# A change to a kernel

A Trainium2 kernel in raw Bass. Each change is traced through the code before it is run; then its result is given, and at the end why.

## The inputs

From the reference program:

~~~python
D_MODEL = 1024
BATCH = 1
SEQ = 256
DEPTH = 2
CHUNK = 64
N_A_LAYERS = DEPTH // 2
N_B_LAYERS = DEPTH - N_A_LAYERS
A_HEADS = 8
A_HEAD_K = 128
A_HEAD_V = 128
A_QK_WIDTH = A_HEADS * A_HEAD_K
A_V_WIDTH = A_HEADS * A_HEAD_V
A_CONV = 4
A_CONV_WIDTH = 2 * A_QK_WIDTH + A_V_WIDTH
A_IN_WIDTH = 2 * A_QK_WIDTH + 2 * A_V_WIDTH + 2 * A_HEADS
B_HEADS = 16
B_HEAD_DIM = 64
B_WIDTH = B_HEADS * B_HEAD_DIM
LEFT_CHUNKS = 8
BAND = (LEFT_CHUNKS + 1) * CHUNK
REL_CLIP = 256
FFN_DIM = 2816
FFN_CONV = 3
EPS = 1e-6
NEG_INF = -1e30
DEPTH_2 = 1
CTX_LEN = 256
GRID_W = 64
RET_HEADS = 4
RET_DK = 128
RET_DV = 128
RET_CHUNK = 128
RET_W = RET_HEADS * RET_DV
RET_SCALE = RET_DK ** -0.5
ATT_HEADS = 8
ATT_KV_HEADS = 2
ATT_GROUP = ATT_HEADS // ATT_KV_HEADS
ATT_HD = 64
ATT_W = ATT_HEADS * ATT_HD
ATT_SCALE = ATT_HD ** -0.5
Q_BLOCK = 128
MIX_W = RET_W + ATT_W
D_FF = 4 * D_MODEL
ROPE_BASE = 10000.0
RQ_OFF = 0
RK_OFF = RQ_OFF + RET_HEADS * RET_DK
RG_OFF = RV_OFF + RET_W
def setup_inputs(seed=0):
    out = dict(first_inputs(seed))
    for name, value in second_inputs(seed + 1).items():
        if name != "x":
            out[name + "_2"] = value
    return out
def setup_inputs(seed=0):
    import zlib
    import numpy as np
    out = dict(_drawn_inputs(seed))
    spreads = {}
    factors = {'a_out_norm': 4.377,
     'kv_norm': 8.0,
     'b_norm': 8.0,
     'b_rel_bias': 4.945,
     'f_norm': 2.922,
     'f_conv_b': 5.925,
     'final_norm': 2.784,
     'norm1_g_2': 8.0,
     'norm2_g_2': 8.0,
     'ret_gn_g_2': 8.0,
     'q_norm_g_2': 8.0,
     'k_norm_g_2': 8.0,
     'final_norm_g_2': 2.738}
    for name, (base, spread) in spreads.items():
        noise = np.random.default_rng([zlib.crc32(name.encode()), seed]).standard_normal(out[name].shape)
        drawn = base * np.exp(spread * noise) if base else spread * noise
        out[name] = jnp.asarray(drawn.astype(out[name].dtype))
    for name, factor in factors.items():
        out[name] = (out[name] * factor).astype(out[name].dtype)
    return out
~~~

## The kernel

This version passes the check below. Parts that the changes do not touch are left out, as marked.

~~~python
from contextlib import ExitStack, contextmanager
import numpy as np
import concourse.bass as bass
from concourse import mybir
F32 = mybir.dt.float32
F32R = mybir.dt.float32r
ALU = mybir.AluOpType
ACT = mybir.ActivationFunctionType
AX = mybir.AxisListType.X
P = 128
SEQ = 256
TT = SEQ // P
D = 1024
# ... lines 14 to 21 left out
F_TILES = FF // P
F_TAPS = 3
# ... lines 24 to 29 left out
SPLIT = 4
BLOCKS = {}
# ... lines 32 to 35 left out
    BLOCKS[_name] = (_n, _count)
# ... lines 37 to 52 left out
BANK = {}
_e = 0
for _name, (_b, _count) in BLOCKS.items():
    BANK[_name] = _e
# ... lines 57 to 67 left out
COLS = {}
# ... lines 69 to 75 left out
CONSTS = {}
# ... lines 77 to 79 left out
    CONSTS[_name] = (_c, _count)
    _c += _count
N_CONSTS = _c
# ... lines 83 to 113 left out
AUX = 4
# ... lines 115 to 125 left out
class Steps:
    def __init__(self, eng, sem):
        self.eng, self.sem, self.n, self.base = eng, sem, 0, 0
    def put(self, ins):
        ins.then_inc(self.sem, 1)
        self.n += 1
        return self.n
    def wait(self, n):
        self.eng.wait_ge(self.sem, self.base + n)
    def do(self, ins):
        self.wait(self.put(ins))
# ... lines 137 to 168 left out
def build(nc, a, out):
    with ExitStack() as ctx:
        def sb(name, shape, dt=F32, where=ctx):
            return where.enter_context(nc.sbuf_tensor(name, shape, dt))
        def sem(name):
            return ctx.enter_context(nc.semaphore(name))
# ... lines 175 to 182 left out
        cst = sb("cst", [P, N_CONSTS])
        rows_a = sb("rows_a", [P, 152])
        stage = sb("stage", [P, 2, 2, SEQ])
        cv = sb("cv", [P, 2, 2, SEQ])
        gate1 = sb("gate1", [P, D])
        gate2 = sb("gate2", [P, D])
# ... lines 189 to 200 left out
        q4 = sb("q4", [P, 2, TT])
# ... lines 202 to 241 left out
        with ExitStack() as s:
            tok = sb("tok", [P, TT, QKV_TILES, HK], where=s)
            feat = sb("feat", [P, QKV_TILES, SEQ], where=s)
            T_ = sb("T_", [P, 16, P], where=s)
            MT = sb("MT", [P, 16, P], where=s)
            U_ = sb("U_", [P, 16, P], where=s)
            AT = sb("AT", [P, 16, P], where=s)
            zs = sb("zs", [P, TT, D], where=s)
            sm = sb("sm", [P, 24, 24], where=s)
            r32 = sb("r32", [P, 3, 32], where=s)
            modw = sb("modw", [P, MOD_RING, D], where=s)
            b8 = sb("b8", [P, 3, 16, 8], where=s)
        a8, t8, d8 = b8[:, 0], b8[:, 1], b8[:, 2]
# ... lines 255 to 261 stand in the diff
            aH = sb("aH", [P, SPLIT, SEQ], F32R, where=s)
            aL = sb("aL", [P, SPLIT, SEQ], F32R, where=s)
            rows_f = sb("rows_f", [P, D], where=s)
        with ExitStack() as s:
# ... lines 266 to 275 left out
        ps = [ctx.enter_context(nc.psum_tensor(f"ps{b}", [P, 512], F32)) for b in range(8)]
# ... lines 277 to 292 left out
        bank_free = sem("bank_free")
        unstaged = sem("unstaged")
        silu_done = sem("silu_done")
# ... lines 296 to 302 left out
        turned = sem("turned")
# ... lines 304 to 319 left out
        dve_s = sem("dve_s")
# ... lines 321 to 324 left out
        cond_ready = sem("cond_ready")
        cond_in = sem("cond_in")
# ... lines 327 to 332 left out
        g_act = sem("g_act")
        g_dve = sem("g_dve")
        g_sum = sem("g_sum")
# ... lines 336 to 340 left out
        sel_pool = sem("sel_pool")
        a8_pool = sem("a8_pool")
        a8_dve = sem("a8_dve")
        sel_pe = sem("sel_pe")
# ... lines 345 to 351 stand in the diff
        exp_act = sem("exp_act")
        kq_pe = sem("kq_pe")
        m_dve = sem("m_dve")
        at_dve = sem("at_dve")
        mt_pe = sem("mt_pe")
        mt_act = sem("mt_act")
        kk_pe = sem("kk_pe")
# ... lines 359 to 409 left out
        def U(name):
            return 2 * BLOCKS[name][0]
# ... lines 412 to 423 left out
        K_ = {n: cst[:, o:o + c] for n, (o, c) in CONSTS.items()}
        ident = K_["ident"]
# ... lines 426 to 487 left out
        def _(pe):
            mm = nc.tensor.matmul
# ... lines 490 to 493 left out
            def bank(name, i, j):
                e = BANK[name] + j
                if not (isinstance(i, int) and e < 4):
                    pe.wait_ge(bank_free, i * 4 + (e - 3))
# ... lines 498 to 501 left out
            def row_scale(name):
                e = r_order.index(name)
                pe.wait_ge(bank_free, BANK[name])
                pe.wait_ge(r_dve, 2 * e + 2)
                mm(ps[(BANK[name] + 3) % 4][:, 0:SEQ], K_["ones"], rdiag[:], start=True, stop=True).then_inc(r_pe, 1)
# ... lines 507 to 616 left out
            def turn_pair(b, bank):
                for k in (2 * b, 2 * b + 1):
                    for t in range(TT):
                        o = (k % 2) * SEQ + t * P
                        tr = nc.tensor.transpose(ps[bank][:, o:o + P], h[:, t, k * P:(k + 1) * P], ident)
                tr.then_inc(turned, 1)
            def turn_added(name, j):
                for b in {0: (), 1: (0,), 2: (1,), 3: (2, 3)}[j]:
                    pe.wait_ge(unstaged, STAGED[name] + b + 1)
                    turn_pair(b, AUX + b)
            def turn_rows(n, rows=xn, first=AUX):
                for t in range(TT):
                    pe.wait_ge(xn_done, 2 * NORMED[n] + t + 1)
                    for k in range(KD):
                        o = (k % 2) * SEQ + t * P
                        tr = nc.tensor.transpose(ps[first + k // 2][:, o:o + P], rows[:, t, k * P:(k + 1) * P], ident)
                        if t == 1 and k % 2:
                            tr.then_inc(turned, 1)
            def ready(n):
# ... lines 636 to 644 stand in the diff
                    o = (8 * t + n) * 32
                    last = mm(ps[0][:, o:o + 32], tok[:, t, n], K_["ones"][:, 0:32], start=True, stop=True)
                last.then_inc(q_ss, 1)
            def to_tok(q):
                if q < 4:
                    pe.wait_ge(mt_act, q + 1)
                f0, t = TOK_HEAD[q]
                for f in range(4):
                    tr = nc.tensor.transpose(ps[TOK_BANK[q]][:, f * P:(f + 1) * P],
# ... lines 654 to 665 stand in the diff
                        last = mm(ps[AUX + g][:, x * P:(x + 1) * P], feat[:, 8 + h0 + x, t * P:(t + 1) * P],
                                  feat[:, f0 + h0 + x, t * P:(t + 1) * P], start=True, stop=True)
                    return last
                def small_rows():
# ... lines 670 to 672 left out
                    for k in range(7, 0, -1):
                        o = (k - 1) % 4 * P
                        last = mm(ps[AUX + (k - 1) // 4][:, o:o + P], sel[:, k - 1], a8.rearrange("p x j -> p (x j)"),
                                  start=True, stop=True)
                        if k in (5, 1):
                            last.then_inc(sel_pe, 1)
                def z(j):
                    token_block(bank("z", 0, j), 0, U("z") + 2 * j, X)
                def turns_of(groups):
# ... lines 682 to 700 stand in the diff
                pe.wait_ge(exp_act, 4)
                pe.wait_ge(tok_act, 4)
                for g in range(4):
                    products(g, 0).then_inc(kq_pe, 1)
            def turn(g, bank):
                for x in range(4):
                    tr = nc.tensor.transpose(ps[bank][:, x * P:(x + 1) * P], T_[:, 4 * g + x], ident)
                return tr
            def delta_pe():
                for e, l in enumerate(LEVELS):
                    final = l == LEVELS[-1]
                    for g in range(4):
# ... lines 713 to 715 left out
                        for x in range(4 * g, 4 * g + 4):
                            o = ps[AUX + g][:, (x % 4) * P:(x % 4 + 1) * P]
# ... lines 718 to 722 left out
                    for g in range(4):
                        if e == 0 and g == 0:
                            pe.wait_ge(bank_free, BANK["z"] + 4)
# ... lines 726 to 752 left out
                heads(4, lambda n: feat[:, 8 + n, P:2 * P], lambda n: T_[:, n], lambda hb: pe.wait_ge(scan_act, 3 + hb))
                pe.wait_ge(q_eps, 1)
                heads(0, lambda n: feat[:, n, P:2 * P], lambda n: T_[:, n])
                heads(6, lambda n: U_[:, 8 + n], lambda n: T_[:, 8 + n], lambda hb: pe.wait_ge(scan_dve, 1 + hb))
                heads(4, lambda n: AT[:, 8 + n], lambda n: P_[:, 8 + n], lambda hb: pe.wait_ge(scan_act, 7 + hb))
# ... lines 758 to 781 left out
            def band_scores(i):
                pe.wait_ge(bank_free, BANK["q"] + i // 2 + 1)
# ... lines 784 to 799 left out
            def band_y(i):
                pe.wait_ge(bank_free, BANK["v"] + i // 2 + 1)
# ... lines 802 to 835 left out
            def ret_turn(part):
                pe.wait_ge(y_rows, part + 1)
                pe.wait_ge(m_od, 3 + part)
# ... lines 839 to 843 left out
            def win_pe(X, C):
# ... lines 845 to 854 left out
                def wide(banks, u, x, free=None):
                    g, w = (u - 2) % 4, weights(u, 2)
                    for t in range(TT):
                        if free:
                            pe.wait_ge(bank_free, bw + free + t)
# ... lines 860 to 865 left out
                def states():
                    pe.wait_ge(m_ck, 4)
                    pe.wait_ge(bank_free, bw + 12)
# ... lines 869 to 943 left out
                pe.wait_ge(bank_free, bw)
# ... lines 945 to 986 left out
                pe.wait_ge(bank_free, bw + 14)
# ... lines 988 to 996 left out
                pe.wait_ge(bank_free, bw + 15)
# ... lines 998 to 1012 left out
                pe.wait_ge(bank_free, bw + 16)
# ... lines 1014 to 1048 left out
            def context_turned():
                pe.wait_ge(bank_free, BANK["win"])
# ... lines 1051 to 1073 left out
        def _(act):
            st = Steps(act, act_s)
            fn = nc.scalar.activation
            def hi(i, per, c):
                if isinstance(i, int) and c >= UNITS:
                    return
                act.wait_ge(unit_in[c % RAW], i * (16 * per // RAW) + 16 * (c // RAW + 1))
                if not (isinstance(i, int) and c < SPLIT):
                    act.wait_ge(unit_done, i * per + (c - SPLIT + 1))
                fn(slot(wH, c), raw[:, c % RAW], ACT.Copy).then_inc(hi_done, 1)
# ... lines 1084 to 1086 left out
            def blocks(name, evacuate, after=None):
                def body(i, j):
                    act.wait_ge(unit_done, i * 8 + (U(name) + 2 * j + 2))
                    evacuate(i, j, ps[(BANK[name] + j) % 4]).then_inc(bank_free, 1)
# ... lines 1091 to 1094 left out
            def turned_pair(n, turn, b, bank, gain, oH):
                act.wait_ge(x_ready, READY[n])
                act.wait_ge(turned, 4 * TURN[turn] + b + 1)
# ... lines 1098 to 1100 left out
            def added(name, n, gain, after=None):
                def part(j):
# ... lines 1103 to 1108 left out
                for j in range(4):
# ... lines 1110 to 1116 left out
                    fn(stage[:, (STAGED[name] + j) % 2].rearrange("p a b -> p (a b)"), ps[(BANK[name] + j) % 4][:],
                       ACT.Copy).then_inc(bank_free, 1)
# ... lines 1119 to 1125 left out
            def projected(name):
# ... lines 1127 to 1130 left out
                for j in range(4):
                    if j < 3:
                        act.wait_ge(unit_done, U(name) + OUT_DONE[j])
                        act.wait_ge(unstaged, STAGED[name] + j - 1)
                        fn(stage[:, (STAGED[name] + j) % 2].rearrange("p a b -> p (a b)"), ps[(BANK[name] + j) % 4][:],
                           ACT.Copy).then_inc(bank_free, 1)
                    else:
# ... lines 1138 to 1140 left out
                        squares_to(slice(768, D), ssq, (0,)).then_inc(sq_done, 2)
                    ahead(0, U(name) + 2 * j)
            def staging(name, func=ACT.Copy, after=None, before=None, before_last=None, unrolled=False):
                def body(i, j):
# ... lines 1145 to 1151 left out
                    fn(stage[:, n % 2].rearrange("p a b -> p (a b)"), b[:], func).then_inc(bank_free, 1)
# ... lines 1153 to 1167 left out
            def first_tiles(name):
                def parts():
                    made(name, SPLIT - 1)
                    for m in range(SPLIT):
                        fn(aH[:, m], act_a[:, m], ACT.Copy).then_inc(a_hi, 1)
                return parts
            def down(name, count, context=None):
                def part(i, j):
                    m = j + SPLIT
                    act.wait_ge(unit_done, i * 4 + (U(name) + j + 1))
                    fn(aH[:, m % SPLIT], act_a[:, one(i * 4 + m)].rearrange("p a n -> p (a n)"),
                       ACT.Copy).then_inc(a_hi, 1)
# ... lines 1180 to 1197 left out
            def scaled(n, turn, gain, bias, oH, xv=xv, banks=(4, 5, 6, 7)):
                if READY[n]:
                    act.wait_ge(x_ready, READY[n])
                if n in GAINED:
                    for b in range(4):
                        act.wait_ge(turned, 4 * TURN[turn] + b + 1)
# ... lines 1204 to 1208 left out
                for b in range(4):
                    if b < 2:
                        act.wait_ge(turned, 4 * TURN[turn] + b + 1)
# ... lines 1212 to 1217 left out
                    fn(oH[:, 2 * b:2 * b + 2], xv[:, 2 * b:2 * b + 2], ACT.Copy).then_inc(x_hi, 1)
# ... lines 1219 to 1222 left out
            def gates_act(part):
                if part == 0:
                    act.wait_ge(consts_in, 32)
                    act.wait_ge(g_dve, 1)
                    ba = sm[:, 12:14, 0:16]
                    fn(sm[:, 2, 0:16].rearrange("p (t n) -> p t n", t=TT), ba[:, :, 0:8], ACT.Exp, scale=-1.0)
                    fn(sm[:, 14, 0:8], rows_a[:, 128:136], ACT.Exp)
                    fn(sm[:, 15, 0:8], rows_a[:, 144:152], ACT.Exp).then_inc(g_act, 1)
                    act.wait_ge(g_dve, 2)
                    fn(sm[:, 4, 0:16], sm[:, 3, 0:16], ACT.Exp).then_inc(g_act, 1)
                else:
                    act.wait_ge(g_dve, 3)
                    fn(sm[:, 6], sm[:, 5], ACT.Ln).then_inc(g_act, 1)
            def query_squares():
                act.wait_ge(silu_done, 4)
                fn(q_sq_rows, feat[:, 0:8].rearrange("p h (t n) -> p h t n", t=TT), ACT.Square).then_inc(q_sq, 1)
            def tok_rows(q):
# ... lines 1240 to 1286 stand in the diff
                    for g in range(4):
                        act.wait_ge(u_pe, 4 * e + g + 1)
                        cp(U_[:, 4 * g:4 * g + 4].rearrange("p a b -> p (a b)"), ps[g][:]).then_inc(u_act, 1)
                def banks(first, bank, o):
# ... lines 1291 to 1300 left out
                banks(3, 6, lambda n: T_[:, n:n + 4])
# ... lines 1302 to 1327 left out
            def values_and_band():
                def v_rows(j):
# ... lines 1330 to 1333 left out
                    last.then_inc(bank_free, 1)
                act.wait_ge(rstd_done, STAT["kv"] + 1)
                act.wait_ge(bank_free, BANK["v"])
# ... lines 1337 to 1351 left out
            def win_act():
# ... lines 1353 to 1360 left out
                def out(bank, o):
                    cp(o, ps[bank][:]).then_inc(bank_free, 1)
                def out2(bank, o):
                    cp(o, ps[bank][:].rearrange("p (t n) -> p t n", t=TT)).then_inc(bank_free, 1)
# ... lines 1365 to 1389 left out
                junk = rope[:].rearrange("p t (n c) -> p (t n) c", c=P)
# ... lines 1391 to 1405 left out
                def ret_hi(part):
                    act.wait_ge(y_pe, RET_Y + part + 1)
                    n = DECAYS[2 * part]
                    cp(zH[:, n:n + 2].rearrange("p a b -> p (a b)"), ps[2 + part][:]).then_inc(y_hi, 1)
# ... lines 1410 to 1453 left out
                for d in range(2):
                    act.wait_ge(m_state, d + 1)
                    cp(s_fb[:, d].rearrange("p a b -> p (a b)"), ps[1 + d][:], scale=HK ** -0.5).then_inc(m_sact, 1)
# ... lines 1457 to 1499 left out
                act.wait_ge(bank_free, bw + WIN_FILLS)
                fn(sg[:], sg[:], ACT.Silu).then_inc(sg_act, 1)
# ... lines 1502 to 1505 left out
            act.dma_start(cst[:, 0:P], a["consts"][:, 0:P]).then_inc(ident_in, 16)
# ... lines 1507 to 1510 left out
            hi(0, 0, 0)
            act.wait_ge(cols_in, 16)
            scaled("a", "a", lambda k: col("a_norm", k), no, xH)
            hi(0, 0, 1)
            hi(0, 0, 2)
            hi(0, 0, 3)
            act.wait_ge(early_in, 16)
            st.put(fn(baH[:], baw[:], ACT.Copy))
            def silu_a(i, j):
# ... lines 1520 to 1531 stand in the diff
                act.wait_ge(unit_done, U("qkv") + 2 * j + 2)
                if j >= 2:
                    act.wait_ge(silu_done, j - 1)
                for f in range(2):
                    w = COLS["a_conv"][0] + (A_TAPS - 1) * QKV_TILES + 2 * j + f
                    fn(cv[:, j % 2, f], b[:, f * SEQ:(f + 1) * SEQ], ACT.Copy, scale=cols[:, w:w + 1]).then_inc(tap_done, 1)
                if j >= 2:
                    act.wait_ge(unstaged, j - 1)
                cp(stage[:, j % 2].rearrange("p a b -> p (a b)"), b[:]).then_inc(bank_free, 1)
# ... lines 1541 to 1555 stand in the diff
            def ffn(l):
                up, down_ = f"up{l}", f"down{l}"
                if l == 1:
                    act.wait_ge(late_in, 64)
                    squares("ctx", ctx_in, xvc[:].rearrange("p (t k) n -> p t (k n)", t=TT))
                wname, si = f"f_conv{l}", 12 + 22 * l
                def silu(i, j):
                    act.wait_ge(unstaged, i * 4 + (STAGED[up] + j + 1))
                    o = cv[:, (STAGED[up] + j) % 2, 0]
                    fn(o, o, ACT.Silu).then_inc(silu_done, 1)
                def body(i, j):
                    ahead(i, U(up) + 2 * j)
                    n, m = STAGED[up] + j, i * 4 + j
                    act.wait_ge(bank_free, i * 4 + (BANK[up] + j + 1))
                    if not (isinstance(i, int) and j < 2):
                        act.wait_ge(prod_done, i * 4 + (PRODS[down_] + j - 1))
                    for f in range(2):
                        c = m + f * F_TILES
                        fn(cv[:, n % 2, f], stage[:, n % 2, f], ACT.Identity,
                           scale=cols[:, one(COLS[wname][0] + (F_TAPS - 1) * 2 * F_TILES + c)],
# ... lines 1576 to 1583 left out
            def part(c):
# ... lines 1585 to 1633 left out
            fn(hf[:, 0], hf[:, 0], ACT.Identity, scale=rstd[:, 0:1]).then_inc(fin_act, 1)
            act.wait_ge(fin_pool, 2)
            act.wait_ge(rstd_done, STAT["fin"] + 2)
            fn(hf[:, 1, 0:512], hf[:, 1, 0:512], ACT.Identity, scale=rstd[:, 1:2]).then_inc(fin_act, 1)
# ... lines 1638 to 1640 left out
        def _(pool):
# ... lines 1642 to 1667 left out
            pool.dma_start(cst[:, P:], a["consts"][:, P:]).then_inc(consts_in, 16)
            for x, o in (("c_2", gate1), ("c_ctx_2", gate2)):
                pool.dma_start(o[:], a[x].partition_broadcast(P).rearrange("p a n -> p (a n)")).then_inc(cond_in, 16)
            def wide(x, n):
                return x.unsqueeze(2).broadcast_to([x.shape[0], x.shape[1], n])
            def four_of(x):
                return x.unsqueeze(1).broadcast_to([x.shape[0], 4, x.shape[1]])
            ptt = nc.gpsimd.tensor_tensor
            beta, ke = sm[:, 0, 0:16], sm[:, 19, 0:16]
            pool.wait_ge(ident_in, 16)
            pool.wait_ge(consts_in, 32)
            pool.wait_ge(silu_done, 8)
            mod_fetch(0)
# ... lines 1681 to 1693 stand in the diff
                ptt(o, i, band8.unsqueeze(1).unsqueeze(3).broadcast_to([P, 4, 16, 8]), ALU.mult).then_inc(a8_pool, 1)
            pool.wait_ge(pw_in, 1)
            inverse_root(r32[:, 2, 16:32], r32[:, 2, 0:16]).then_inc(pw_out, 1)
            pool.wait_ge(pw_out, 1)
            vb = sm[:, 23, 0:16]
            ptt(vb, r32[:, 2, 16:32], beta, ALU.mult).then_inc(pool_s, 1)
            pool.wait_ge(pool_s, 3)
            pool.wait_ge(g_act, 4)
            pool.wait_ge(tok_act, 4)
            for o, x, n in ((tok[:, 0, 16:24], vb[:, 0:8], 4), (tok[:, 1, 16:24], vb[:, 8:16], 6)):
                ptt(o, o, wide(x, HK), ALU.mult).then_inc(scan_pool, 1)
                mod_fetch(n)
            pool.wait_ge(bank_free, BANK["z"] + 4)
            for t in range(TT):
                z = zs[:, t].rearrange("p (a b) -> p a b", a=8)
                ptt(z, z, rows_a[:, 0:128].unsqueeze(1).broadcast_to([P, 8, 128]), ALU.mult).then_inc(scan_pool, 1)
                mod_fetch((10, 12)[t])
            pool.wait_ge(tok_act, 6)
            ptt(tok[:, 0, 8:16], tok[:, 0, 8:16], wide(ke[:, 0:8], HK), ALU.mult).then_inc(scan_pool, 1)
# ... lines 1713 to 1735 left out
            inverse_root(r4[:].rearrange("p a t -> p (a t)"), q4[:].rearrange("p a t -> p (a t)")).then_inc(rstd_done, 2)
# ... lines 1737 to 1748 left out
            for part in range(2):
                c = slice(DECAYS[2 * part] * P, (DECAYS[2 * part] + 2) * P)
                x = rows_c[:, c].unsqueeze(1).broadcast_to([P, TT, 2 * P])
                ptt(sg[:, :, c], sg[:, :, c], x, ALU.mult).then_inc(sg_pool, 1)
# ... lines 1753 to 1762 left out
            for t in range(TT):
                pool.wait_ge(res_done, RES["x2"] + t + 1)
                ptt(hf[:, t, 0:512], h[:, t, 0:512], rows_f[:, 0:512], ALU.mult).then_inc(fin_pool, 1)
# ... lines 1766 to 1769 left out
        def _(dve):
# ... lines 1771 to 1774 left out
            def bc(x, n):
                return x.unsqueeze(2).broadcast_to([x.shape[0], x.shape[1], n])
            def rep(x, n):
                return x.unsqueeze(1).broadcast_to([x.shape[0], n, x.shape[1]])
            def four(x):
                return x.rearrange("p (a b) -> p a b", a=4)
            def rest(o, x, hi):
                return tt(o, x, hi.bitcast(F32), ALU.subtract)
            def lo(i, per, c):
                if isinstance(i, int) and c >= UNITS:
                    return
                dve.wait_ge(hi_done, i * per + (c + 1))
                rest(slot(wL, c), raw[:, c % RAW], slot(wH, c)).then_inc(lo_done, 1)
# ... lines 1788 to 1810 left out
            def free(name, i, j):
                dve.wait_ge(bank_free, i * 4 + (BANK[name] + j + 1))
# ... lines 1813 to 1829 left out
            def scaled(n, turn, gain, bias, oH, oL, xv=xv, banks=(4, 5, 6, 7)):
# ... lines 1831 to 1836 left out
                for b in range(4):
                    if b < 2:
                        dve.wait_ge(turned, 4 * TURN[turn] + b + 3)
# ... lines 1840 to 1889 left out
            def residual(name, gate):
                for j in range(4):
# ... lines 1892 to 1898 left out
                    for t in range(TT):
# ... lines 1900 to 1904 left out
                        else:
                            last.then_inc(bank_free, 1)
# ... lines 1907 to 1933 left out
            def scale_diagonal(n):
                dve.wait_ge(rstd_done, STAT[n] + 1)
                for t in range(TT):
                    ts(rdiag[:, t * P:(t + 1) * P], ident, rstd[:, t:t + 1], None, ALU.mult).then_inc(r_dve, 1)
            def row_scale(name):
                e = r_order.index(name)
                dve.wait_ge(r_pe, e + 1)
                nc.vector.tensor_copy(rcol[:], ps[(BANK[name] + 3) % 4][:, 0:SEQ]).then_inc(r_done, 1)
# ... lines 1942 to 1951 left out
            def gates_in(ba, v):
                nc.vector.tensor_copy(ba, ps[AUX + 1][:, 0:32].rearrange("p (t n) -> p t n", t=TT)).then_inc(g_dve, 1)
                dve.wait_ge(g_dve, 1)
                st.do(tt(v(1), ba[:, :, 8:16], rep(rows_a[:, 136:144], TT), ALU.add))
                st.do(ts(sm[:, 3, 0:16], sm[:, 1, 0:16], -1.0, None, ALU.mult))
                tt(sm[:, 3, 0:16], sm[:, 3, 0:16], sm[:, 1, 0:16], ALU.min).then_inc(g_dve, 1)
            def gates_sigmoid(ba, v):
                dve.wait_ge(g_act, 1)
# ... lines 1960 to 1962 left out
                dve.wait_ge(g_act, 2)
                ts(sm[:, 5], sm[:, 4], 1.0, None, ALU.add).then_inc(g_dve, 1)
            def gates_log(ba, v):
                dve.wait_ge(g_dve, 3)
                st.do(ts(sm[:, 7], sm[:, 5], 1.0, None, ALU.is_equal))
                st.do(stt(sm[:, 9], sm[:, 5], -1.0, sm[:, 7], ALU.add, ALU.add))
                st.do(nc.vector.reciprocal(sm[:, 9], sm[:, 9]))
                dve.wait_ge(g_act, 3)
                st.do(tt(sm[:, 8], sm[:, 6], sm[:, 7], ALU.add))
                st.do(tt(sm[:, 8], sm[:, 8], sm[:, 4], ALU.mult))
                st.do(tt(sm[:, 8], sm[:, 8], sm[:, 9], ALU.mult))
                st.put(nc.vector.tensor_copy(lg[:], sm[:, 8, 16:24]))
                st.do(stt(sm[:, 1, 0:16], sm[:, 1, 0:16], 0.0, sm[:, 8, 0:16], ALU.max, ALU.add))
                stt(v(10), v(1), -1.0, rep(sm[:, 14, 0:8], TT), ALU.mult, ALU.mult).then_inc(g_dve, 1)
            gc, beta, eg = (sm[:, k, 0:16] for k in (16, 0, 17))
            q_floor, k_ss, kb = (sm[:, k, 0:16] for k in (11, 21, 22))
# ... lines 1979 to 1994 stand in the diff
                    st.do(ts(r32[:, 2, c], k_ss[:, c], EPS, None, ALU.add))
                    last = nc.vector.reciprocal(kb[:, c], r32[:, 2, c])
                    if half:
                        last.then_inc(pw_in, 1)
# ... lines 1999 to 2003 left out
                def system(g):
                    dve.wait_ge(exp_act, g + 1)
                    for x in range(4):
                        n = 4 * g + x
                        last = stt(T_[:, n], ps[AUX + g][:, x * P:(x + 1) * P], kb[:, n:n + 1], U_[:, n], ALU.mult, ALU.mult)
                    last.then_inc(m_dve, 1)
                def small(g):
                    dve.wait_ge(a8_pool, g + 1)
                    nc.vector.tensor_reduce(a8[:, 4 * g:4 * g + 4], U_[:, 4 * g:4 * g + 4].rearrange("p x (b j) -> p x j b", j=8),
                                            AX, ALU.add).then_inc(a8_dve, 1)
                def small_inverse():
                    rows = [None] + [ps[AUX + (k - 1) // 4][:, (k - 1) % 4 * P:((k - 1) % 4 + 1) * P].rearrange("p (x j) -> p x j", j=8)
# ... lines 2016 to 2018 left out
                    st.do(stt(t8[:, :, 0:7], rows[7][:, :, 0:7], K_["neg7"], rep(K_["eye8"][:, 0:7], 16), ALU.mult, ALU.add))
                    for k in range(6, 0, -1):
                        if k == 4:
                            dve.wait_ge(sel_pe, 2)
                        st.do(tt(d8[:, :, 0:k], rows[k][:, :, 0:k], bc(t8[:, :, k], k), ALU.mult))
                        st.do(tt(t8[:, :, 0:k], t8[:, :, 0:k], d8[:, :, 0:k], ALU.subtract))
                    for g in range(4):
                        o = T_[:, 4 * g:4 * g + 4].rearrange("p x (b j) -> p x b j", j=8)
                        x = t8[:, 4 * g:4 * g + 4].unsqueeze(2).broadcast_to([P, 4, 16, 8])
# ... lines 2028 to 2047 stand in the diff
                small(2)
                small(3)
                lo(0, 8, U("z") + SPLIT + 3)
                small_inverse()
                lo(0, 8, U("z") + 4 + SPLIT)
                dve.wait_ge(up_exp, 4)
                for g in range(4):
                    q4 = slice(4 * g, 4 * g + 4)
                    dve.wait_ge(kq_pe, g + 1)
                    tt(AT[:, q4], four(ps[AUX + g][:]), AT[:, q4], ALU.mult).then_inc(at_dve, 1)
                lo(0, 8, U("z") + 5 + SPLIT)
                ahead(0, U("z") + 6)
            def delta():
                dve.wait_ge(cond_ready, 1)
                for e, l in enumerate(LEVELS):
                    s, final = 1 << l, l == LEVELS[-1]
                    part = lambda x, odd: x.rearrange("p x (n h s) -> p x n h s", h=2, s=s)[:, :, :, odd]
                    packed = lambda g: four(ps[AUX + g][:])[:, :, 0:64].rearrange("p x (n s) -> p x n s", s=s)
                    for g in range(4):
                        q4 = slice(4 * g, 4 * g + 4)
                        dve.wait_ge(dbl_pe, 8 * e + g + 1)
                        if final:
                            tt(P_[:, q4], four(ps[AUX + g][:]), rep(join[:, e], 4), ALU.mult).then_inc(dbl_dve, 1)
                        else:
                            m = halves(join[:, e], l, 0).unsqueeze(1).broadcast_to([P, 4, 64 // s, s])
                            tt(part(P_[:, q4], 0), packed(g), m, ALU.mult).then_inc(dbl_dve, 1)
                    if not final:
                        mod_sums(2)
                    for g in range(4):
                        q4 = slice(4 * g, 4 * g + 4)
# ... lines 2078 to 2082 left out
                dve.wait_ge(g_act, 4)
# ... lines 2084 to 2109 left out
                def low(t):
                    for g in range(2):
                        dve.wait_ge(y_hi, 2 * t + g + 1)
                        c = slice(t * P, (t + 1) * P)
                        rest(xL[:, 4 * g:4 * g + 4, c], four(ps[OUT_BANK[t][g]][:]), xH[:, 4 * g:4 * g + 4, c]).then_inc(y_ready, 1)
# ... lines 2115 to 2134 left out
            def values_and_band():
# ... lines 2136 to 2149 left out
                def probabilities(i):
# ... lines 2151 to 2155 left out
                    tt(p_b[:, b, 0:2, 256:384], p_b[:, b, 0:2, 256:384], bc(r[:, :, 0], P), ALU.mult).then_inc(b_prob, 1)
# ... lines 2157 to 2160 left out
                def low(i):
# ... lines 2162 to 2178 left out
            def win_dve():
# ... lines 2180 to 2185 left out
                def key_squares():
                    dve.wait_ge(bank_free, bw + 2)
                    for t in range(TT):
# ... lines 2189 to 2193 left out
                        st.put(last) if t == 0 else last.then_inc(pw_in, 1)
                def query_squares(t):
                    x, _ = heads(t)
                    dve.wait_ge(bank_free, bw + 7 + t)
                    st.do(tt(asq[:, 0:8], x[:, 0:8], x[:, 0:8], ALU.mult))
                    st.do(nc.vector.tensor_reduce(st_a[:, t, 0, 0:8], asq[:, 0:8], AX, ALU.add))
                    ts(st_a[:, t, 0, 0:8], st_a[:, t, 0, 0:8], 1.0 / ATT_D, EPS, ALU.mult, ALU.add).then_inc(pw_in, 1)
# ... lines 2201 to 2232 left out
                def context_keys(t):
                    dve.wait_ge(m_dec, 1)
                    dve.wait_ge(bank_free, bw + 9 + t)
# ... lines 2236 to 2336 left out
                def ret_lo(part):
                    n = DECAYS[2 * part]
                    dve.wait_ge(y_hi, RET_Y + part + 1)
# ... lines 2340 to 2364 left out
                dve.wait_ge(bank_free, bw + 11)
# ... lines 2366 to 2368 left out
                dve.wait_ge(bank_free, bw + 12)
# ... lines 2370 to 2384 left out
                dve.wait_ge(bank_free, bw + 13)
                rotate(0, 0, 3)
                ahead_lo(21)
                dve.wait_ge(bank_free, bw + 14)
# ... lines 2389 to 2450 left out
            def beta_copy(j):
                if j == 3:
                    dve.wait_ge(ba_done, 1)
                    nc.vector.tensor_copy(rdiag[0:16, :], ps[AUX][0:16, 0:SEQ]).then_inc(ba_rows, 1)
# ... lines 2455 to 2468 left out
            def convolve(j):
                marks = [0, 0]
                for d in range(1, A_TAPS):
                    for f in range(2):
                        o, x = cv[:, j % 2, f], stage[:, j % 2, f]
                        w = COLS["a_conv"][0] + (A_TAPS - 1 - d) * QKV_TILES + 2 * j + f
                        if d == 1:
                            dve.wait_ge(tap_done, TAPS["qkv"] + 2 * j + f + 1)
# ... lines 2477 to 2500 left out
            def ffn(l):
                up, wname, si = f"up{l}", f"f_conv{l}", 12 + 22 * l
                row_scale(up)
                def product(i, j):
                    n = STAGED[up] + j
                    dve.wait_ge(silu_done, i * 4 + (si + j + 1))
                    tt(act_a[:, one(i * 4 + j)].rearrange("p a n -> p (a n)"), cv[:, n % 2, 0], cv[:, n % 2, 1],
                       ALU.mult).then_inc(prod_done, 1)
                def body(i, j):
# ... lines 2510 to 2512 left out
                    tt(stage[:, n % 2], ps[(BANK[up] + j) % 4][:].rearrange("p (f n) -> p f n", f=2), rep(rcol[:], 2),
                       ALU.mult).then_inc(bank_free, 1)
                    ahead(i, U(up) + 2 * j)
                    dve.wait_ge(bank_free, i * 4 + (BANK[up] + j + 1))
# ... lines 2517 to 2680 left out
~~~

## The check

Each version is built for the chip and then run in the instruction-level simulator with its race detector on. The run must end, and the outputs must be finite and agree with the reference within bounds. A version can fail by a data race, a semaphore race, a deadlock, NaN or inf, wrong values, a read of memory that it has not written, or a refusal by the build. The simulator fills memory that was never written with NaN and refuses most reads of bytes that still belong to an earlier tile.

## Change 1, to the kernel above

~~~diff
--- before.py
+++ after.py
@@ -255,7 +255,6 @@
         sel = stage[:].rearrange("p a b n -> p (a b n)")[:, 0:7 * P].rearrange("p (k n) -> p k n", k=7)
         q_sq_rows = tok[:, :, 0:8].rearrange("p t h n -> p h t n")
         P_ = feat[:, 16:24, :].rearrange("p a (b c) -> p (a b) c", b=2)
-        dG = [zs[:, g // 2, (g % 2) * 512:(g % 2 + 1) * 512].rearrange("p (a b) -> p a b", a=4) for g in range(4)]
         modw2, = place(80.1875, ("modw2", [P, MOD_RING, D]))
         with ExitStack() as s:
             act_a = sb("act_a", [P, FF2_TILES, SEQ], where=s)
@@ -345,7 +344,6 @@
         arg_dve = sem("arg_dve")
         up_exp = sem("up_exp")
         k_scale = sem("k_scale")
-        dg_act = sem("dg_act")
         diff_dve = sem("diff_dve")
         arg_pool = sem("arg_pool")
         row_pe = sem("row_pe")
@@ -636,9 +634,16 @@
                 pe.wait_ge(x_ready, READY[n] + 4)
             def gate_sums():
                 pe.wait_ge(g_dve, 4)
+                pe.wait_ge(bank_free, BANK["qkv"] + 9)
                 for t in range(TT):
-                    mm(ps[7][:, 8 * t:8 * t + 8], K_["tri"], sm[:, 10, 8 * t:8 * t + 8], start=True, stop=True)
-                mm(ps[7][:, 16:24], K_["ones"], sm[:, 10, 0:8], start=True, stop=True).then_inc(g_sum, 1)
+                    mm(ps[0][:, 8 * t:8 * t + 8], K_["tri"], sm[:, 10, 8 * t:8 * t + 8], start=True, stop=True)
+                mm(ps[0][:, 16:24], K_["ones"], sm[:, 10, 0:8], start=True, stop=True).then_inc(g_sum, 1)
+                for g in range(4):
+                    for x in range(4):
+                        n = 4 * g + x
+                        last = mm(ps[AUX + g][:, x * P:(x + 1) * P], sm[:, 10, n:n + 1].broadcast_to([P, P]), K_["tri"],
+                                  start=True, stop=True)
+                    last.then_inc(row_pe, 1)
             def query_sums(t):
                 pe.wait_ge(q_sq, 1)
                 for n in range(8):
@@ -654,12 +659,6 @@
                                              feat[:, f0 + f, t * P:(t + 1) * P], ident)
                 tr.then_inc(tok_pe, 1)
             def delta_front_pe():
-                def row(g):
-                    pe.wait_ge(dg_act, g + 1)
-                    if g == 3:
-                        pe.wait_ge(g_dve, 5)
-                    mm(ps[AUX + g][:], K_["ones"], dG[g].rearrange("p a b -> p (a b)"),
-                       start=True, stop=True).then_inc(row_pe, 1)
                 def products(g, f0):
                     t, h0 = g // 2, 4 * (g % 2)
                     for x in range(4):
@@ -682,19 +681,18 @@
                     for g in groups:
                         pe.wait_ge(m_dve, g + 1)
                         turn(g, AUX + g).then_inc(mt_pe, 1)
-                for g in range(4):
-                    row(g)
-                z(0)
+                pe.wait_ge(silu_done, 8)
                 for g in range(4):
                     pe.wait_ge(diff_dve, g + 1)
                     products(g, 8).then_inc(kk_pe, 1)
+                pe.wait_ge(g_dve, 5)
+                z(0)
                 z(1)
-                turns_of((0, 1))
-                z(2)
-                turns_of((2, 3))
+                turns_of(range(4))
                 pe.wait_ge(silu_done, 12)
                 for q in range(4):
                     to_tok(q)
+                z(2)
                 small_rows()
                 z(3)
                 pe.wait_ge(dbl_dve, 4)
@@ -1240,47 +1238,41 @@
                 f0, t = TOK_HEAD[q]
                 act.wait_ge(tok_pe, q + 1)
                 cp(tok[:, t, f0:f0 + 4].rearrange("p a b -> p (a b)"), ps[TOK_BANK[q]][:]).then_inc(tok_act, 1)
+            def lower(g):
+                act.wait_ge(arg_dve, g + 1)
+                fn(U_[:, 4 * g:4 * g + 4], U_[:, 4 * g:4 * g + 4], ACT.Exp).then_inc(exp_act, 1)
             def delta_front_act():
-                act.wait_ge(cond_in, 32)
-                fn(gate1[:], gate1[:], ACT.Silu)
-                fn(gate2[:], gate2[:], ACT.Silu).then_inc(cond_ready, 1)
-                act.wait_ge(g_dve, 5)
-                fn(sm[:, 17, 0:16], sm[:, 16, 0:16], ACT.Exp)
-                fn(sm[:, 19, 0:8], sm[:, 18, 0:8], ACT.Exp).then_inc(g_act, 1)
                 def z(j):
                     act.wait_ge(unit_done, U("z") + 2 * j + 2)
-                    if j == 0:
-                        act.wait_ge(row_pe, 4)
                     fn(zs[:, :, j * 256:(j + 1) * 256], ps[(BANK["z"] + j) % 4][:].rearrange("p (t n) -> p t n", t=TT),
                        ACT.Silu).then_inc(bank_free, 1)
                     if j:
                         ahead(0, U("z") + 2 * j)
-                def lower(g):
-                    act.wait_ge(arg_dve, g + 1)
-                    fn(U_[:, 4 * g:4 * g + 4], U_[:, 4 * g:4 * g + 4], ACT.Exp).then_inc(exp_act, 1)
                 def upper(g):
                     act.wait_ge(arg_pool, g + 1)
                     fn(AT[:, 4 * g:4 * g + 4], AT[:, 4 * g:4 * g + 4], ACT.Exp).then_inc(up_exp, 1)
                 def turned(g):
                     act.wait_ge(mt_pe, g + 1)
                     cp(MT[:, 4 * g:4 * g + 4].rearrange("p a b -> p (a b)"), ps[AUX + g][:]).then_inc(mt_act, 1)
-                lower(0)
-                lower(1)
-                hi(0, 8, U("z") + SPLIT)
-                lower(2)
-                lower(3)
-                hi(0, 8, U("z") + SPLIT + 1)
+                act.wait_ge(g_dve, 5)
+                fn(sm[:, 17, 0:16], sm[:, 16, 0:16], ACT.Exp)
+                fn(sm[:, 19, 0:8], sm[:, 18, 0:8], ACT.Exp).then_inc(g_act, 1)
                 for g in range(4):
                     upper(g)
+                hi(0, 8, U("z") + SPLIT)
+                silu_a(0, BLOCKS["qkv"][1] - 1)
+                hi(0, 8, U("z") + SPLIT + 1)
                 z(0)
+                query_squares()
+                act.wait_ge(cond_in, 32)
+                fn(gate1[:], gate1[:], ACT.Silu)
+                fn(gate2[:], gate2[:], ACT.Silu).then_inc(cond_ready, 1)
                 z(1)
-                turned(0)
-                turned(1)
-                z(2)
-                turned(2)
-                turned(3)
+                for g in range(4):
+                    turned(g)
                 for q in range(4):
                     tok_rows(q)
+                z(2)
                 z(3)
             def delta_act():
                 for e in range(len(LEVELS)):
@@ -1520,12 +1512,6 @@
                 n = STAGED["qkv"] + j
                 act.wait_ge(unstaged, i * 4 + (n + 1))
                 fn(feat[:, bass.ds((i * 4 + j) * 2, 2)], cv[:, n % 2], ACT.Silu).then_inc(silu_done, 1)
-            def row_diagonals(g):
-                act.wait_ge(g_dve, 4)
-                for x in range(4):
-                    n = 4 * g + x
-                    last = fn(dG[g][:, x], K_["tri"], ACT.Copy, scale=sm[:, 10, n:n + 1])
-                last.then_inc(dg_act, 1)
             def input_block(j):
                 b = ps[(BANK["qkv"] + j) % 4]
                 hi(0, 8, U("qkv") + 2 * j + SPLIT)
@@ -1541,15 +1527,14 @@
                 hi(0, 8, U("qkv") + 2 * j + SPLIT + 1)
             for j in range(BLOCKS["qkv"][1]):
                 if j == BLOCKS["qkv"][1] - 1:
-                    query_squares()
+                    silu_a(0, j - 1)
+                    for g in range(4):
+                        lower(g)
                 input_block(j)
-                if j:
+                if 0 < j < BLOCKS["qkv"][1] - 1:
                     silu_a(0, j - 1)
                 if j in (5, 6):
                     gates_act(j - 5)
-                if j >= 8:
-                    row_diagonals(j - 8)
-            silu_a(0, BLOCKS["qkv"][1] - 1)
             delta_front_act()
             delta_act()
             added("wo_a", "f0", lambda k: col("f_norm0", k))
@@ -1681,13 +1666,13 @@
             eye, band8, eye8 = (cst[:, CONSTS[n][0]:CONSTS[n][0] + CONSTS[n][1]] for n in ("ident", "band8", "eye8"))
             x = eye8.unsqueeze(1).broadcast_to([P, 16, 8])
             ptt(t8, x, x, ALU.mult).then_inc(pool_s, 1)
+            pool.wait_ge(arg_dve, 4)
+            for g in range(4):
+                part = slice(4 * g, 4 * g + 4)
+                ptt(AT[:, part], AT[:, part], four_of(cst[:, CONSTS["upT"][0]:CONSTS["upT"][0] + P]), ALU.add).then_inc(arg_pool, 1)
             pool.wait_ge(unstaged, 12)
             x = eye.rearrange("p (b k) -> p k b", k=8)[:, 1:8].unsqueeze(3).broadcast_to([P, 7, 16, 8])
             ptt(sel.rearrange("p k (b j) -> p k b j", j=8), x, x, ALU.mult).then_inc(sel_pool, 1)
-            for g in range(4):
-                part = slice(4 * g, 4 * g + 4)
-                pool.wait_ge(arg_dve, g + 1)
-                ptt(AT[:, part], AT[:, part], four_of(cst[:, CONSTS["upT"][0]:CONSTS["upT"][0] + P]), ALU.add).then_inc(arg_pool, 1)
             for g in range(4):
                 pool.wait_ge(m_dve, g + 1)
                 o, i = (y[:, 4 * g:4 * g + 4].rearrange("p x (b j) -> p x b j", j=8) for y in (U_, T_))
@@ -1979,16 +1964,21 @@
             join = K_["join"].rearrange("p (l n) -> p l n", l=4)
             def gate_sums():
                 dve.wait_ge(g_sum, 1)
-                st.do(nc.vector.tensor_copy(sm[:, 16, 0:16], ps[7][:, 0:16]))
-                tt(sm[:, 18, 0:8], ps[7][:, 16:24], sm[:, 16, 0:8], ALU.subtract).then_inc(g_dve, 1)
+                st.do(nc.vector.tensor_copy(sm[:, 16, 0:16], ps[0][:, 0:16]))
+                tt(sm[:, 18, 0:8], ps[0][:, 16:24], sm[:, 16, 0:8], ALU.subtract).then_inc(g_dve, 1)
+                for g in range(4):
+                    q4 = slice(4 * g, 4 * g + 4)
+                    dve.wait_ge(row_pe, g + 1)
+                    tt(AT[:, q4], four(ps[AUX + g][:]), bc(gc[:, q4], P), ALU.subtract).then_inc(diff_dve, 1)
+                    dve.wait_ge(diff_dve, g + 1)
+                    tt(U_[:, q4], rep(K_["low"], 4), AT[:, q4], ALU.subtract).then_inc(arg_dve, 1)
             def delta_front():
                 def key_sums(half):
                     for g in (2 * half, 2 * half + 1):
                         dve.wait_ge(kk_pe, g + 1)
                         for x in range(4):
                             n = 4 * g + x
-                            junk = cv[:].rearrange("p a b n -> p (a b n)")[:, (n % 8) * P:(n % 8 + 1) * P]
-                            st.put(nc.vector.tensor_tensor_reduce(junk, ps[AUX + g][:, x * P:(x + 1) * P], ident, 1.0, 0.0,
+                            st.put(nc.vector.tensor_tensor_reduce(T_[:, n], ps[AUX + g][:, x * P:(x + 1) * P], ident, 1.0, 0.0,
                                                                   ALU.mult, ALU.add, k_ss[:, n:n + 1]))
                     st.wait(st.n)
                     c = slice(8 * half, 8 * half + 8)
@@ -2028,20 +2018,14 @@
                         m = K_["band8"].unsqueeze(1).unsqueeze(3).broadcast_to([P, 4, 16, 8])
                         dve.wait_ge(mt_pe, g + 1)
                         tt(o, x, m, ALU.mult).then_inc(dbl_dve, 1)
-                for g in range(4):
-                    q4 = slice(4 * g, 4 * g + 4)
-                    dve.wait_ge(row_pe, g + 1)
-                    tt(AT[:, q4], four(ps[AUX + g][:]), bc(gc[:, q4], P), ALU.subtract).then_inc(diff_dve, 1)
-                    dve.wait_ge(diff_dve, g + 1)
-                    tt(U_[:, q4], rep(K_["low"], 4), AT[:, q4], ALU.subtract).then_inc(arg_dve, 1)
-                lo(0, 8, U("z") + SPLIT)
                 key_sums(0)
                 system(0)
                 system(1)
-                lo(0, 8, U("z") + SPLIT + 1)
+                lo(0, 8, U("z") + SPLIT)
                 key_sums(1)
                 system(2)
                 system(3)
+                lo(0, 8, U("z") + SPLIT + 1)
                 small(0)
                 small(1)
                 lo(0, 8, U("z") + SPLIT + 2)
~~~

### Trace

1. The diff, hunk by hunk.
- The `dG` views of `zs` and the semaphore `dg_act` go.
- PE `gate_sums`: `ps[7]` becomes `ps[0]`, with a new wait on `bank_free`. Sixteen row matmuls into `ps[AUX + g]` (banks 4 to 7) follow, and `row_pe` moves here.
- PE `delta_front_pe`: `row` goes; waits `silu_done` 8 and `g_dve` 5 are added; the `kk` products now precede z(0), and z(2) follows `to_tok`.
- ACT: `lower` moves into the qkv loop ahead of `input_block(11)`; `silu_a(11)`, `query_squares` and the gate Silus move into `delta_front_act`.
- Pool: the `upT` additions to `AT` move ahead of `sel`, behind `arg_dve` 4.
- DVE: the `AT`/`U_` differences move into `gate_sums`; the `key_sums` scratch moves from `cv` to `T_`; two `lo` calls move.

2. Does `ps[0]` belong to anyone else in `gate_sums`? There are 24 feature tiles in blocks of two, so 12 qkv blocks, j = 0 to 11, on `ps[(BANK["qkv"] + j) % 4]`. With base 0, bank 0 holds blocks 0, 4 and 8, then z(0) as block 12. `bank_free` at 9 is the evacuation of block 8. z(0) itself needs only `bank_free` 9, so it could overwrite the sums, but `pe.wait_ge(g_dve, 5)` stands before it. The fifth `g_dve` is the subtraction that reads `ps[0][:, 16:24]`, and the copy of columns 0:16 was waited on by `st.do`. Bank 0 is protected at both ends.

3. Are banks 4 to 7 idle when the rows are written? The beta path reads `ps[AUX]` and `ps[AUX + 1]` on DVE; `gates_in` reads the latter and gives `g_dve` 1. PE waits `g_dve` 4 first. The next writer is `products(g, 8)`, behind `diff_dve` g+1, which the reader of bank 4+g increments. Bank 4+g is therefore never written while DVE reads it.

4. Is the new matmul legal and equal in value? `sm[:, 10, n:n + 1].broadcast_to([P, P])` is a stationary operand with a free step of 0; dim 0 is still one row per partition, as the Trainium skill's SBUF page requires. Output (m, c) is the sum over k of g[k]·tri[k, c], independent of m, which is what ones times tri scaled by g gave. For g = 0, n runs 0 to 3; for g = 2, 8 to 11; for g = 3, 12 to 15. Each output is 128 fp32 columns and four fill one bank exactly. Every one has `start=True`, so clearing the bank's bits harms no accumulation. `sm` row 10 is complete at `g_dve` 4. `row_pe` on the fourth matmul suffices because matmuls complete in order.

5. DVE differences. `gc` is row 16, waited on through `st.do`. For g = 0, `row_pe` 1, `AT[:, 0:4]` written, `diff_dve` 1 waited on, then `U_[:, 0:4]` and `arg_dve` 1. g = 3 ends at 4 on both. Only one input is PSUM. ACT exponentiates `U_` after `arg_dve`; Pool adds to `AT` only after `arg_dve` 4, when DVE's last read of `AT` is over. `upper(g)` follows `arg_pool`. All three engines have a semaphore between them.

6. Could ACT's early `lower` calls block the ring? At j = 11 ACT runs `silu_a(10)`, needing `unstaged` 11 from `convolve(10)`, whose taps come from `input_block(10)`. It then waits `arg_dve` 1 to 4. That needs PE `gate_sums`, hence `bank_free` 9, incremented by `input_block(8)`. On DVE, `gate_sums` must precede `convolve(11)`, whose taps come from `input_block(11)` behind `lower`; on PE it must follow the issue of block 8. The call sites of both `gate_sums` are left out, so this part cannot be closed. Block 11's `hi` for units 22 and 23 is issued in `input_block(9)`, so PE need not wait for `input_block(11)` to issue that block.

7. Silu counts. The loop calls `silu_a` for 0 to 9 at j = 1 to 10, then 10 at j = 11 explicitly; the guard excludes a second call. Index 11 follows in `delta_front_act`. That is twelve increments in order, and `input_block(11)`'s wait for 10 is met.

8. Weight units after the loop, with U("z") = 24. `hi(28)` waits `unit_done` 25, the first unit of z(0). PE reaches z(0) after the four `kk` products, which need `silu_done` 8, `diff_dve` 4 and nothing from ACT's later work. `silu_a(11)` needs `unstaged` 12. `hi(29)` waits 26, the end of z(0). z(1) uses units 26 and 27, already converted during block 11. After z(1), ACT's `ahead` does `hi` 30 and 31, at `unit_done` 27 and 28. No circle appears.

9. DVE then runs `key_sums(0)`, systems 0 and 1, `lo(28)`, `key_sums(1)`, systems 2 and 3, `lo(29)`. PE `turns_of(range(4))` needs `m_dve` 4, which needs only `lo(28)`. ACT `turned` comes after z(1), PE `to_tok` waits `mt_act`, z(2) needs `lo` 28 and 29, and ACT reads z(2) after `tok_rows(3)`. `small_rows` follows z(2); `sel_pe` then releases `small_inverse`. `lo(31)` precedes that, so z(3) has its units. The order is consistent.

10. Scratch in `T_`: `key_sums(0)` writes `T_` 0 to 7 and `st.wait(st.n)` drains them before `system` writes the same tiles. Is `cv` still free of danger? It is no longer written there, which matters because `silu_a(11)` reads it late. The move removes that overlap.

11. Removed waits. ACT's `row_pe` 4 before z(0) guarded `dG` in `zs`; that alias is gone. `dg_act` has no remaining waiter. `sel` in `stage` still waits `unstaged` 12. `kk` reads `feat` 8 to 15, now covered by `silu_done` 8.

12. `query_squares` now sits after z(0) and writes `tok` tiles 0 to 7. Its reader `query_sums` waits `q_sq`, but its call site is left out; it would have to follow z(0) on PE. The later wait on `q_eps` stands in the closing heads of the delta, compatible with that. Whether any early buffer shares bytes with `U_` or `AT` is likewise in unprinted placements.

13. Weighing: no printed line yields a race, wrong sum or illegal operand. The riskiest new access is the reuse of `ps[0]` between block 8 and z(0), closed by `bank_free` 9 and `g_dve` 5. The remaining danger is a deadlock through an unprinted `gate_sums` or `query_sums` call site. The forecast is a pass.

Verdict before the run: it passes the check (chance of passing: 72 in 100).

### Result

The version passed the check. It also gave the right result on a Trainium2 chip.

## Why change 1 passed

A near version failed with a data race:

~~~text
RaceCondition: Single-core race (core 0)
WRITE(cv) without proper synchronization with prior op WRITE(cv) which is DVE instruction #139, but this WRITE is only synchronized with DVE instructions through #138.
Prior Instruction I-8647 : DVE TensorScalarPtr wait:S[dve_s]>=72 out=[dt.float32@cv_set+515:[[1024, 128], [1, 253]]] in=[dt.float32@stage_set+512:[[1024, 128], [1, 253]], dt.float32@cols_set+78:[[552, 128], [1, 1]], dt.float32@cv_set+515:[[1024, 128], [1, 253]]] op0=AluOpType.mult reverse0=False op1=AluOpType.add reverse1=False apply_transpose=False is_tensor_scalar_addr=False is_scalar_tensor_tensor=True is_tensor_tensor_scan=False negate_second_output=False  update:S[dve_s]++1
[cut]
~~~

From that version to this one:

~~~diff
--- before.py
+++ after.py
@@ -1979,6 +1979,5 @@
                         for x in range(4):
                             n = 4 * g + x
-                            junk = cv[:].rearrange("p a b n -> p (a b n)")[:, (n % 8) * P:(n % 8 + 1) * P]
-                            st.put(nc.vector.tensor_tensor_reduce(junk, ps[AUX + g][:, x * P:(x + 1) * P], ident, 1.0, 0.0,
+                            st.put(nc.vector.tensor_tensor_reduce(T_[:, n], ps[AUX + g][:, x * P:(x + 1) * P], ident, 1.0, 0.0,
                                                                   ALU.mult, ALU.add, k_ss[:, n:n + 1]))
                     st.wait(st.n)
~~~

The weak point is the scratch output of `key_sums`. Block 11's convolution works in `cv` slot 1 (elements 512 to 1023), which `silu_a(11)` then reads.

In the kernel before the change, `lo(0, 8, U("z") + SPLIT)` stood ahead of `key_sums(0)`. It waits `hi_done` 29, and ACT issued that `hi` after `silu_a(11)`, which waits `unstaged` 12. So the junk writes to `cv` came after the convolution. The change moves this `lo` behind `system(1)`, `hi(28)` ahead of `silu_a(11)`, and the `diff_dve` waits, which also stood between the convolution and `key_sums(0)`, ahead of `convolve(11)`. `key_sums(0)` then waits only `kk_pe`, whose chain asks for `silu_done` 8 and `diff_dve`, nothing of block 11's convolution.

The near version kept `junk` in `cv`. Its message names a prior DVE write I-8647 at `cv_set+515`, 253 elements: slot 1, f = 0, tap 3, likely of block 11. The later writer is cut; likely n = 4, elements 512 to 639. DVE was synchronized only through #138, the prior write being #139. The checker's rule, from the message, is that program order on DVE does not order two overlapping writes.

This version writes `T_[:, n]`, and `st.wait(st.n)` drains those writes before `system` rewrites the same tiles. In the near version `silu_a(11)` reading slot 1 is a likely second, cross-engine hazard (no message printed here shows it).

The trace in hindsight. Step 10 decided it: it closed the new scratch with `st.wait(st.n)` and saw that leaving `cv` matters. It named only ACT's read; the reported pair is two DVE writes. Step 11's list omits the waits that used to guard `cv`: the moved `lo`, and the `diff_dve` waits that stood after `convolve(11)`.

Step 5, "DVE's last read of `AT` is over", is false: DVE reads `AT` again in `tt(AT[:, q4], four(ps[AUX + g][:]), AT[:, q4], ALU.mult)`, behind `up_exp` 4, so nothing breaks. Step 1 misreads two lines: the gate Silus already stood in `delta_front_act` and only move later in it, and the wait on `g_dve` 5 is not new, since it stood in `row` for g = 3.

Steps 6 and 12 rested on left-out call sites of `gate_sums` and `query_sums` and unprinted placements; step 8's `ahead` is also unprinted. The pass settles the deadlock doubt of those call sites for this build. Step 13 ranked `ps[0]` as riskiest, a real reuse that its two waits do close.

To carry over. When a change moves a wait later on an engine, list the scratch writes it used to precede and check what now orders each with the buffer's last writer and reader, even a writer on the same engine.
